# A change to a kernel

A Trainium2 kernel in raw Bass. Each change is traced through the code before it is run; then its result is given, and at the end why.

## The inputs

From the reference program:

~~~python
D_MODEL = 1024
BATCH = 1
SEQ = 256
DEPTH = 1
PLE_DIM = 256
D_FF = 2816
FFN_RES_WEIGHT = 0.5
NORM_EPS = 1e-6
Q_BLOCK = 128
MLA_HEADS = 8
MLA_NOPE = 64
MLA_ROPE = 32
MLA_QK = MLA_NOPE + MLA_ROPE
MLA_V = 64
Q_LORA = 384
KV_LORA = 256
ROPE_BASE = 10000.0
SB_HEADS = 8
SB_HEAD_DIM = 64
SB_WIDTH = SB_HEADS * SB_HEAD_DIM
MLA_WIDTH = MLA_HEADS * MLA_V
COL_CQ = Q_LORA
COL_CKV = KV_LORA
COL_KROPE = MLA_ROPE
COL_SB = 3 * SB_WIDTH
COL_GATES = 2 * D_MODEL
IN_COLS = COL_CQ + COL_CKV + COL_KROPE + COL_SB + COL_GATES
SPLITS = list(np.cumsum([COL_CQ, COL_CKV, COL_KROPE, COL_SB])[:])
DEPTH_2 = 2
N_A_LAYERS = DEPTH_2 // 2
N_B_LAYERS = DEPTH_2 - N_A_LAYERS
N_HEADS = 16
HEAD_DIM = 64
N_KV_GROUPS = 4
HEADS_PER_GROUP = N_HEADS // N_KV_GROUPS
D_FF_2 = 4 * D_MODEL
CONV_WIDTH = 3
CMP_BLOCK = 32
CMP_STRIDE = 16
SEL_BLOCK = 64
SEL_TOP_N = 16
WINDOW = 512
PHI_HIDDEN = 256
N_BUCKETS = 32
MAX_DISTANCE = 128
EPS = 1e-6
NEG_INF = -1e30
FORCED_SCORE = 1e9
def setup_inputs(seed=0):
    out = dict(first_inputs(seed))
    for name, value in second_inputs(seed + 1).items():
        if name != "x":
            out[name + "_2"] = value
    return out
def setup_inputs(seed=0):
    import zlib
    import numpy as np
    out = dict(_drawn_inputs(seed))
    spreads = {}
    factors = {'ffn1_norm': 5.319,
     'mix_norm': 4.787,
     'q_latent_norm': 8.0,
     'kv_latent_norm': 8.0,
     'q_head_norm': 8.0,
     'k_head_norm': 8.0,
     'ffn2_norm': 16.116,
     'ple_norm': 200.0,
     'kv_norm_2': 10.466,
     'cmp_pe_k_2': 200.0,
     'cmp_pe_v_2': 155.781,
     'rel_bias_2': 9.742,
     'norm_mix_2': 3.404,
     'norm_mlp_2': 8.0,
     'p': 5.334,
     'w_ple_gate': 7.445,
     'w_ple_proj': 5.198}
    for name, (base, spread) in spreads.items():
        noise = np.random.default_rng([zlib.crc32(name.encode()), seed]).standard_normal(out[name].shape)
        drawn = base * np.exp(spread * noise) if base else spread * noise
        out[name] = __import__('jax').numpy.asarray(drawn.astype(out[name].dtype))
    for name, factor in factors.items():
        out[name] = (out[name] * factor).astype(out[name].dtype)
    return out
~~~

## The kernel

This version passes the check below. Parts that the changes do not touch are left out, as marked.

~~~python
from contextlib import ExitStack
import numpy as np
import concourse.bass as bass
from concourse import mybir
F32 = mybir.dt.float32
F32R = mybir.dt.float32r
BF16 = mybir.dt.bfloat16
I32 = mybir.dt.int32
ALU = mybir.AluOpType
ACT = mybir.ActivationFunctionType
AX = mybir.AxisListType
P = 128
S = 256
D = 1024
KT = D // P
# ... lines 16 to 19 left out
RING = 3
CH = 2048
HEADS, NOPE, ROPE = 8, 64, 32
QK = NOPE + ROPE
NCMP = S // 16 - 1
NVALID0 = 7
G_HEADS = 16
PAIRS = G_HEADS // 2
LINE = 384
SKEW = LINE + 1
UPDATES = 4
# ... lines 31 to 37 stand in the diff
    C[_name] = _at
    _at += _n
# ... lines 40 to 47 stand in the diff
           ("blk_v", 1), ("o_nsa", 4), ("mlp1", 4)]
PC, NP, _at = {}, {}, 0
for _name, _n in _pieces:
    PC[_name], NP[_name] = _at, _n
    _at += _n
_small = [("ffn1", 8), ("mix", 8), ("c_q", 3), ("c_kv", 2), ("ffn2", 8), ("ple", 8), ("mix0", 8),
          ("mlp0", 8), ("kv", 8), ("mix1", 8), ("mlp1", 8), ("final", 8), ("conv_w", 24),
# ... lines 55 to 62 left out
CN, _at = {}, 0
for _name, _n in _const:
    CN[_name] = _at
    _at += _n
N_CONST = _at
ACC, TURN, SUMS = 0, 4, 7
# ... lines 69 to 89 left out
class Steps:
    def __init__(self, eng, sem):
        self.eng, self.sem, self.n = eng, sem, 0
    def inc(self, ins):
        ins.then_inc(self.sem, 1)
        self.n = self.n + 1
    def wait(self):
        self.eng.wait_ge(self.sem, self.n)
    def done(self, ins):
        self.inc(ins)
        self.wait()
def program(nc, x_t, p_t, positions, weights, small, consts, rel_bias, bias_rows, bias_skew, out):
    with ExitStack() as ctx:
        def sb(name, shape, dt=F32):
            return ctx.enter_context(nc.sbuf_tensor(name, shape, dt))
        def sem(name):
            return ctx.enter_context(nc.semaphore(name))
        bank = ctx.enter_context(nc.psum_tensor("bank", [P, 8, 512], F32))
        raw = sb("raw", [P, RING, CH])
        w_hl = sb("w_hl", [P, RING, 2, CH], F32R)
        w_hi, w_lo = w_hl[:, :, 0, :], w_hl[:, :, 1, :]
        h = sb("h", [P, KT, S])
# ... lines 112 to 127 stand in the diff
        t_ab = sb("t_ab", [P, 2, S])
        r_lat = sb("r_lat", [P, 2, S])
        r_tok = sb("r_tok", [P, 2, 2])
        t_m = sb("t_m", [P, S])
        sv = sb("sv", [P, 2, 512])
        mv = sb("mv", [P, 2, 512])
        par = sb("par", [P, N_SMALL])
        con = sb("con", [P, N_CONST])
        ones = sb("ones", [P, P])
        zeros = sb("zeros", [P, 512], BF16)
# ... lines 138 to 142 left out
        raw_landed = [sem(f"raw_landed{i}") for i in range(RING)]
        hi_split, lo_split, chunk_used = sem("hi_split"), sem("lo_split"), sem("chunk_used")
        first_hi, first_lo = sem("first_hi"), sem("first_lo")
        x_in, small_in, con_in, relb_in, pos_in, p_in = (
            sem("x_in"), sem("small_in"), sem("con_in"), sem("relb_in"), sem("pos_in"), sem("p_in"))
        setup = sem("setup")
        sq_ready, ss_ready, ms_ready, r0_ready = sem("sq_ready"), sem("ss_ready"), sem("ms_ready"), sem("r0_ready")
        op_hi, op_lo = sem("op_hi"), sem("op_lo")
        second_out, sig_in = sem("second_out"), sem("sig_in")
        ffn_sig, hid_full, hid_hi, hid_lo = sem("ffn_sig"), sem("hid_full"), sem("hid_hi"), sem("hid_lo")
        acc_ready, h_upd, drained = sem("acc_ready"), sem("h_upd"), sem("drained")
        dve_step, act_step = sem("dve_step"), sem("act_step")
        ab_ready, sum_ready, r_ready, rt_mm, conv_full = (
            sem("ab_ready"), sem("sum_ready"), sem("r_ready"), sem("rt_mm"), sem("conv_full"))
        rope_ang, rope_sin = sem("rope_ang"), sem("rope_sin")
        sv_done, qk_raw, ss_head = sem("sv_done"), sem("qk_raw"), sem("ss_head")
        rq_mm, rq_done = sem("rq_mm"), sem("rq_done")
        r_head, bc_ready, normed, rot_ready, rope_cos, roped = (
            sem("r_head"), sem("bc_ready"), sem("normed"), sem("rot_ready"), sem("rope_cos"), sem("roped"))
        m_scores, m_max, m_exp, m_prob, m_pt, m_ptc, m_pv = (
            sem("m_scores"), sem("m_max"), sem("m_exp"), sem("m_prob"), sem("m_pt"), sem("m_ptc"), sem("m_pv"))
        s_z, s_abs, s_min, s_ln, s_l, s_e, s_x, s_a, s_pv = (
            sem("s_z"), sem("s_abs"), sem("s_min"), sem("s_ln"), sem("s_l"), sem("s_e"), sem("s_x"), sem("s_a"),
            sem("s_pv"))
        merged_done = sem("merged_done")
        ple_sig = sem("ple_sig")
        bias_ready, bias_out, bias_in = sem("bias_ready"), sem("bias_out"), sem("bias_in")
        bias_mm = sem("bias_mm")
        gates_done, ple_raw, g_raw = sem("gates_done"), sem("ple_raw"), sem("g_raw")
        kv_done, blk_ready = sem("kv_done"), sem("blk_ready")
        phi_t = sem("phi_t")
# ... lines 174 to 180 stand in the diff
            sem("n_scores"), sem("n_max"), sem("n_exp"), sem("n_pt"), sem("n_ptc"), sem("n_ptd"),
            sem("n_pv"))
        y_ready, stored = sem("y_ready"), sem("stored")
        def col(name, i=0, n=1):
            return par[:, SM[name] + i:SM[name] + i + n]
        def cst(name, n, i=0):
            return con[:, CN[name] + i:CN[name] + i + n]
        ident = cst("ident", P)
        flat = lambda t: t[:, :, :].rearrange("p a b -> p (a b)")
        x_flat, sq_flat, y_flat = flat(x_f), flat(sq), flat(y_f)
        x_hlf = x_hl[:, :, :, :].rearrange("p a b c -> p (a b c)")
        x_hf, x_lf = x_hlf[:, 0:KT * S], x_hlf[:, KT * S:2 * KT * S]
        two = lambda ap: ap.rearrange("p (a b) -> p a b", a=2)
        r_two = r_sb[:, :].rearrange("p (a b) -> p a b", a=1).to_broadcast([P, 2, S])
# ... lines 195 to 199 left out
        v_cmp = mv[:, 0, 0:64]
        c_stat = mv[:, 1, 160:288].rearrange("p (a q h) -> p a q h", a=4, q=2)
        k_cmp = mv[:, 1, 0:64].rearrange("p (j e n) -> p j e n", j=2, e=2)
        nsa_g = mv[:, 1, 64:160].rearrange("p (a b) -> p a b", a=2)
        cmp_hid = sv[:, 0, 0:240].rearrange("p (w k n) -> p w k n", w=2, k=2)
# ... lines 205 to 212 stand in the diff
        c_t = y_flat[:, 1024:2048]
        c_n = (NVALID0, NCMP)
        cos_part = (v_pad[64:96, :, 0:S], t_ab[64:96, :, :])
# ... lines 216 to 219 left out
        n_q, n_ks, n_kw, n_vs, n_vw = heads[:, 0:8, :], heads[:, 8:10, :], heads[:, 10:12, :], heads[:, 12:14, :], heads[:, 14:16, :]
# ... lines 221 to 225 left out
        def n_scaled(eng, t, q):
            ap, n = (n_own[t % 3], 128) if q == 0 else (n_far[t % 3], 256)
            ap = ap.rearrange("p (e b n) -> p e b n", e=2, b=2)
            fac = n_stat[t % 3][:, 3, q, :, :].rearrange("p e (b n) -> p e b n", n=1).to_broadcast([P, 2, 2, n])
# ... lines 230 to 251 left out
        def _(pool):
# ... lines 253 to 258 left out
            def low(stage):
                b = HID[stage]
                for j in range(UPS[stage]):
                    pool.wait_ge(hid_hi, b + j + 1)
                    if stage in ("ffn1", "ffn2"):
                        at, src = slice(j, j + 1), hid_f[:, 0:1, :]
                    else:
                        at, src = slice(2 * j, 2 * j + 2), hid_f[:, :, :]
# ... lines 267 to 278 left out
            nc.gpsimd.memset(v_pad[:, :, 0:2], 0.0).then_inc(setup, 1)
# ... lines 280 to 282 left out
            pool.dma_start(bass.AP(tensor=bias_skew, offset=0, ap=[[P * SKEW, G_HEADS], [SKEW, P], [1, LINE]]),
                           bass.AP(tensor=bias_rows, offset=0, ap=[[LINE, G_HEADS], [0, P], [1, LINE]])
# ... lines 285 to 289 left out
            low("ffn2")
            low("mlp0")
            pool.wait_ge(chunk_used, C["mlp0"] + 2 * MF)
            toeplitz = bass.AP(tensor=bias_skew, offset=P - 1, ap=[[LINE, P], [P * SKEW, G_HEADS], [1, S]])
            pool.dma_start(gate_or_bias[:, :, :], toeplitz).then_inc(bias_in, 16)
            pool.wait_ge(bias_in, 16)
            pool.wait_ge(op_lo, PC["blk_v"] + 1)
            nc.gpsimd.memset(y_flat[:, 0:1024], 0.0).then_inc(setup, 1)
            for t in range(PAIRS):
                pool.wait_ge(n_fac, t + 1)
                n_scaled(nc.gpsimd, t, 0).then_inc(n_own_done, 1)
                n_scaled(nc.gpsimd, t, 1).then_inc(n_far_done, 1)
            low("mlp1")
        @block.scalar
        def _(act):
            st = Steps(act, act_step)
            def split(c, s, turn):
                act.wait_ge(raw_landed[s], 16 * turn)
                nc.scalar.activation(w_hi[:, s, :], raw[:, s, :], ACT.Copy).then_inc(hi_split, 1)
            def nxt(c):
                if c + RING < N_CHUNKS:
                    act.wait_ge(chunk_used, c + 1)
                    split(c + RING, c % RING, (c + RING) // RING + 1)
# ... lines 313 to 319 left out
            def hi(dst, src, full_sem=None, full_value=None, free=None):
                if full_sem is not None:
                    act.wait_ge(full_sem, full_value)
                if free is not None:
                    act.wait_ge(chunk_used, free)
                nc.scalar.activation(dst, src, ACT.Copy).then_inc(op_hi, 1)
# ... lines 326 to 507 left out
            def conv_turn(i):
# ... lines 509 to 512 left out
                nc.scalar.activation(y_h[:, bass.ds(i * 2, 2), :], y_f[:, bass.ds(i * 2, 2), :], ACT.Copy).then_inc(op_hi, 1)
# ... lines 514 to 521 left out
            ups("mlp0")
            downs("mlp0", "kv", x_h)
            c = C["kv_raw"]
# ... lines 525 to 539 stand in the diff
                    act.wait_ge(phi_hid, 1)
                nc.scalar.activation(t_exp[0:60, :], bank[0:60, PHI_BANK[w], 0:256], ACT.Sigmoid).then_inc(phi_sig, 1)
            phi_gate(0)
            nxt(C["phi"] + 1)
            nxt(C["phi"] + 2)
            phi_gate(1)
            nc.scalar.preload_act_table_set("natural_log_exp_and_others")
            nxt(C["phi"] + 3)
            def n_exps(k):
                act.wait_ge(n_max, k + 1)
# ... lines 550 to 556 stand in the diff
                if t >= 2:
                    act.wait_ge(n_pv, t - 1)
                if e == 0:
# ... lines 560 to 584 stand in the diff
            hi(y_h[:, 6:8, :], two(bank[:, 1, :]), n_pv, PAIRS)
            w = C["nsa_out"]
            norm("mlp1", x_h, w, (w, w + 1, w + 2), w + 3)
# ... lines 588 to 590 left out
        def _(dve):
# ... lines 592 to 596 left out
            def nxt(c):
                if c + RING < N_CHUNKS:
                    split(c % RING, c + RING + 1)
# ... lines 600 to 605 left out
            def lo(dst, src, hi_part):
                made[0] += 1
                dve.wait_ge(op_hi, made[0])
                V.tensor_tensor(dst, src, hi_part.bitcast(F32), ALU.subtract).then_inc(op_lo, 1)
            def rsqrt(name, ss, rows=slice(0, P), width=D, r_out=None, last=None):
# ... lines 611 to 616 left out
                ins = V.scalar_tensor_tensor(out=r_out, in0=t_a[rows, :], scalar=1.5, in1=t_exp[rows, :],
# ... lines 618 to 622 left out
            def gained_lo(dst, src, hi_part, name, a, b):
                made[0] += 1
                dve.wait_ge(op_hi, made[0])
                for t in range(a, b):
                    ins = V.scalar_tensor_tensor(out=dst[:, t - a, :], in0=src[:, t - a, :], scalar=col(name, t),
# ... lines 628 to 949 left out
            def conv_turn(i):
                st.n = i * 8 + n
                for j in range(2):
# ... lines 953 to 957 left out
                    for k in range(3):
                        tap = 2 - k
                        w = par[:, bass.ds(i * 2 + (SM["conv_w"] + 8 * tap + j), 1)]
                        src = v_pad[:, j, tap:tap + S]
# ... lines 962 to 969 left out
                V.tensor_tensor(t_ab[:, :, :], two(bank[:, TURN + 2, :]), r_two, ALU.mult).then_inc(drained, 1)
# ... lines 971 to 973 left out
                dve.wait_ge(op_hi, i + (PC["conv"] + 1))
                V.tensor_tensor(y_l[:, bass.ds(i * 2, 2), :], y_f[:, bass.ds(i * 2, 2), :],
                                y_h[:, bass.ds(i * 2, 2), :].bitcast(F32), ALU.subtract).then_inc(op_lo, 1)
# ... lines 977 to 985 left out
            factor("mlp0")
            st.done(V.tensor_tensor(t_b[:, :], r_sb[:, :], r_sb[:, :], ALU.mult))
            ups("mlp0")
# ... lines 989 to 1028 stand in the diff
                                       scalar=0.125, in1=r_two, op0=ALU.mult, op1=ALU.mult).then_inc(q_done, 1)
# ... lines 1030 to 1045 stand in the diff
                                ALU.mult).then_inc(phi_hid, 1)
            phi_silu(0)
            nxt(C["phi"] + 1)
            nxt(C["phi"] + 2)
            phi_silu(1)
            dve.wait_ge(bias_in, 16)
            def n_tops(k):
                t, e, ns = k // 2, k % 2, n_stat[k // 2 % 3]
                bias = gate_or_bias[:, NSA_ORDER[k], :]
                dve.wait_ge(n_scores, k + 1)
                if t >= 3:
                    dve.wait_ge(n_pt, 2 * (t - 2))
                a, b = bank[:, 2 + e, :], bank[:, 4, 256 * e:256 * e + 256]
                for m, (dst, src) in enumerate(zip(n_parts(k), (a[:, 0:256], a[:, 256:512], b[:, 0:128],
# ... lines 1060 to 1069 stand in the diff
                                                                        at % 12:at % 12 + 2]
                dve.wait_ge(n_exp, 8 * t + 8)
                V.reciprocal(ns[:, 3], ns[:, 2]).then_inc(n_rec, 1)
                dve.wait_ge(n_rec, t + 1)
                V.tensor_tensor(ns[:, 3], ns[:, 3], g, ALU.mult).then_inc(n_fac, 1)
            def n_copies(t):
                dve.wait_ge(n_pt, 2 * t + 2)
                if t >= 2:
                    dve.wait_ge(n_pv, t - 1)
# ... lines 1079 to 1108 stand in the diff
            dve.wait_ge(setup, 6)
            for q in range(2):
                c = c_p[:, q, :, :, 0:c_n[q]]
                first = (159, 31)[q]
                bs = gate_or_bias[:, :, first:256:16].rearrange("p (g t) n -> p t g n", g=4)
                src = bank[:, q, :].rearrange("p (t g n) -> p t g n", t=4, g=4)[:, :, :, 0:c_n[q]]
                st.done(V.tensor_tensor(c, src, bs, ALU.add))
# ... lines 1116 to 1144 stand in the diff
            lo(y_l[:, 6:8, :], two(bank[:, 1, :]), y_h[:, 6:8, :])
            project_out("nsa_out", "mlp1", x_h, x_l)
            factor("mlp1")
            st.done(V.tensor_tensor(t_b[:, :], r_sb[:, :], r_sb[:, :], ALU.mult))
# ... lines 1149 to 1151 left out
            for t in range(KT):
                ins = V.scalar_tensor_tensor(out=x_f[:, t, :], in0=h[:, t, :], scalar=col("final", t),
# ... lines 1154 to 1157 left out
        def _(pe):
            mm = nc.tensor.matmul
            def product(out_, s, c, m, x, start, stop, **kw):
                mm(out_, w_hi[:, s, c:c + m], x[:, 0, :], start=start, stop=False, **kw)
                mm(out_, w_hi[:, s, c:c + m], x[:, 1, :], start=False, stop=False, **kw)
                return mm(out_, w_lo[:, s, c:c + m], x[:, 0, :], start=False, stop=stop, **kw)
# ... lines 1164 to 1167 left out
            def arrived(count):
                pe.wait_ge(lo_split, count)
            def pair(s, bk, x, pieces=None):
                if pieces is None:
                    for t in range(2):
                        for k in range(KT):
                            last = product(bank[:, bk, t * S:(t + 1) * S], s, k * 256 + t * P, P, x[:, k, :, :],
# ... lines 1175 to 1177 left out
                for p in range(n):
                    pe.wait_ge(op_lo, PC[pieces] + p + 1)
                    for t in range(2):
                        for k in range(KT // n * p, KT // n * (p + 1)):
                            last = product(bank[:, bk, t * S:(t + 1) * S], s, k * 256 + t * P, P, x[:, k, :, :],
                                           k == 0 and t == 0, k == KT - 1, skip_group_check=True)
                return last
            def up(s, slot, x, pieces=None, first=False):
                if pieces is None:
                    for t in range(2):
                        for k in range(KT):
                            last = wide(bank[:, 2 * slot + t, :], s, k * 256 + t * P, P, x[:, k, :, :], k == 0,
# ... lines 1190 to 1192 left out
                for p in range(n):
# ... lines 1194 to 1199 left out
                    for t in range(2):
                        for k in range(KT // n * p, KT // n * (p + 1)):
                            last = wide(bank[:, 2 * slot + t, :], s, k * 256 + t * P, P, x[:, k, :, :], k == 0,
                                        k == KT - 1)
                return last
            def tokens(s, bk, width, kts, x, base, first, last_):
                for t in range(2):
                    for n, k in enumerate(kts):
                        tok = slice(t * P, t * P + P)
                        c = base + n * width if isinstance(base, int) else base[n]
                        o = bk(t)
                        a, b = x[:, k, 0, tok], x[:, k, 1, tok]
                        wh, wl = w_hi[:, s, c:c + width], w_lo[:, s, c:c + width]
                        kw = dict(skip_group_check=True)
                        mm(o, a, wh, start=first and n == 0, stop=False, **kw)
                        mm(o, a, wl, start=False, stop=False, **kw)
                        ins = mm(o, b, wh, start=False, stop=last_ and n == len(kts) - 1, **kw)
                return ins
# ... lines 1218 to 1396 left out
            for half in range(2):
                for w in range(2):
# ... lines 1399 to 1401 left out
                    for o in range(4):
                        dst = bank[:, 4 * half + 2 * w + o // 2, (o % 2) * S:(o % 2) * S + S]
                        for k in range(4):
                            last = product(dst, c % RING, k * 512 + o * P, P, y_hl[:, 4 * w + k, :, :], k == 0, k == 3)
# ... lines 1406 to 1412 left out
            for o in range(KT):
                for k in range(2):
                    last = product(bank[:, 4 + o // 2, (o % 2) * S:(o % 2) * S + S], C["ple_proj"] % RING,
                                   k * D + o * P, P, x_hl[:, k, :, :], k == 0, k == 1)
            last.then_inc(chunk_used, 1)
            for j in range(1, 4):
# ... lines 1419 to 1421 left out
                pair(PLE_GATE[j] % RING, j, y_hl).then_inc(chunk_used, 1)
            c = C["conv_in"]
            for j in range(3):
                arrived(c + j + 1)
                pair((c + j) % RING, TURN + j, x_hl, "mix0" if j == 0 else None).then_inc(chunk_used, 1)
                if j == 0:
                    sum_squares(7)
            with pe.Fori(1, 4) as i:
                for j in range(3):
                    arrived(i * 3 + (c + j + 1))
                    pe.wait_ge(drained, i * 3 + (DRAIN["conv"] + j - 2))
                    pair((c + j) % RING, TURN + j, x_hl).then_inc(chunk_used, 1)
            project("conv_out", range(4), y_hl, "conv")
            feed_forward("mlp0", x_hl, 8)
            project("kv_raw", [TURN], x_hl, "kv")
            sum_squares(9)
            c = C["kv_raw"] + 1
            arrived(c + 1)
# ... lines 1440 to 1450 stand in the diff
                c = NSA_Q[j]
                arrived(c + 1)
                pair(c % RING, NSA_Q_BANK[j], y_hl, "mix1" if j == 0 else None).then_inc(chunk_used, 1)
            def n_score(t):
                if t >= 1:
                    pe.wait_ge(n_max, 2 * t)
                j = t // 4
                def piece(e, o, tok, keys):
                    r = slice(64 * e, 64 * e + 64)
                    return mm(o, n_q[r, t, tok], heads[r, keys[0], keys[1]], start=True, stop=True, **kw)
                q0, q1 = slice(0, 128), slice(128, 256)
                sel, win = (8 + j, slice(0, 256)), (10 + j, slice(0, 256))
                near = (slice(8 + j, 12, 2), slice(0, 128))
                piece(0, bank[:, 4, 0:256], q0, near).then_inc(n_near, 1)
                piece(1, bank[:, 3, 0:256], q1, sel)
                piece(0, bank[:, 2, 0:256], q1, sel)
                piece(1, bank[:, 3, 256:512], q1, win)
                piece(0, bank[:, 2, 256:512], q1, win).then_inc(n_scores, 1)
                pe.wait_ge(n_near, t + 1)
                piece(1, bank[:, 4, 256:512], q0, near).then_inc(n_scores, 1)
            def n_turn(t):
                for e in range(2):
# ... lines 1473 to 1484 left out
                    T(b[:, 128:256], w1[:, 128:256], ident).then_inc(n_pt, 1)
            def n_out(t):
                pe.wait_ge(n_ptc, t + 1)
                pe.wait_ge(n_ptd, t + 1)
                pe.wait_ge(n_ptx, t + 1)
                if t >= 4 and t % 2 == 0:
                    pe.wait_ge(op_lo, PC["o_nsa"] + t // 2 - 1)
                for part in range(5):
                    for e in range(2):
# ... lines 1494 to 1497 left out
                        if part == 0:
                            mm(o, n_vs[:, 0, cols], nt[:, 0:256], start=True, stop=False, **kw)
                        elif part == 1:
                            mm(o, n_vw[:, 0, cols], nt[:, 256:512], start=False, stop=False, **kw)
                        elif part == 2:
                            mm(o, v_cmp[own, :], c_t[own, (t % 4) * S:(t % 4) * S + S], start=False, stop=False, **kw)
                        elif part == 3:
                            mm(o[:, 128:256], n_vs[:, 1, cols], nt[:, 512:640], start=False, stop=False, **kw)
# ... lines 1506 to 1539 stand in the diff
            for g in range(4):
# ... lines 1541 to 1556 stand in the diff
                at = (t % 4) * 128 + (t // 4) * 64
                for q in range(2):
# ... lines 1559 to 1570 stand in the diff
                            at = (i % 2) * S + q * P
# ... lines 1572 to 1577 stand in the diff
            pe.wait_ge(op_lo, PC["o_nsa"] + 3)
            project("nsa_out", range(4), y_hl, "o_nsa")
            feed_forward("mlp1", x_hl, 10)
            sum_squares(11)
NSA_ORDER = [(2 * (t // 4) + e) * 4 + t % 4 for t in range(8) for e in range(2)]
def make_constants():
    c = np.zeros((P, N_CONST), np.float32)
# ... lines 1585 to 1611 left out
def pack_weights(w):
    chunks = []
    def add(a):
        a = a.reshape(P, -1)
        n = -(-a.shape[1] // CH) * CH
        a = np.concatenate([a, np.zeros((P, n - a.shape[1]), np.float32)], 1)
        chunks.extend(a[:, k:k + CH] for k in range(0, n, CH))
    def rows(a, kt=None):
        return a.reshape(-1, P, a.shape[1]).transpose(1, 0, 2)
# ... lines 1621 to 1643 left out
    kv = w["w_kv_up"][0].reshape(256, 8, 2, 64)
    add(rows(kv.transpose(0, 2, 1, 3).reshape(256, 1024)))
    pairs(w_in[:, 2208:])
    for half in range(2):
# ... lines 1648 to 1653 left out
    add(rows(w["w_ple_proj"][0]))
    pairs(gate[:, 256:])
    a_in = w["a_w_in_2"][0]
    tile = lambda k, t: a_in[:, k * D + t * P:k * D + t * P + P]
    for i in range(4):
        for a, b in ((tile(1, 2 * i), tile(2, 2 * i)), (tile(1, 2 * i + 1), tile(2, 2 * i + 1)),
                     (tile(0, 2 * i), tile(0, 2 * i + 1))):
# ... lines 1661 to 1675 stand in the diff
    assert out.shape == (N_CHUNKS, P, CH), out.shape
    return out
def pack_small(w):
    s = np.zeros((P, N_SMALL), np.float32)
    s_cols = lambda v: v.reshape(-1, P).T
# ... lines 1681 to 1718 left out
~~~

## The check

Each version is built for the chip and then run in the instruction-level simulator with its race detector on. The run must end, and the outputs must be finite and agree with the reference within bounds. A version can fail by a data race, a semaphore race, a deadlock, NaN or inf, wrong values, a read of memory that it has not written, or a refusal by the build. The simulator fills memory that was never written with NaN and refuses most reads of bytes that still belong to an earlier tile.

## Change 1, to the kernel above

~~~diff
--- before.py
+++ after.py
@@ -31,7 +31,7 @@
 _sizes = [("ffn1", FF + FF // 2), ("latent", 3), ("sb_q", 2), ("sb_k", 2), ("sb_v", 2), ("q_up", 2),
           ("kv_up", 1), ("gates", 8), ("branch", 4), ("w_out", 4), ("ffn2", FF + FF // 2),
           ("ple_gate0", 1), ("ple_proj", 1), ("ple_gate", 3), ("conv_in", 12), ("conv_out", 4), ("mlp0", 2 * MF),
-          ("kv_raw", 2), ("k_att", 2), ("v_att", 2), ("nsa_q0", 1), ("nsa_gate", 1), ("phi", 4), ("nsa_q", 3),
+          ("kv_raw", 2), ("k_att", 2), ("nsa_q0", 1), ("nsa_gate", 1), ("phi", 4), ("nsa_q", 3), ("v_att", 2),
           ("nsa_out", 4), ("mlp1", 2 * MF)]
 C, _at = {}, 0
 for _name, _n in _sizes:
@@ -40,8 +40,8 @@
 N_CHUNKS = _at
 assert N_CHUNKS % RING == 0
 NSA_Q = [C["nsa_q0"]] + [C["nsa_q"] + j for j in range(3)]
-NSA_Q_BANK = (6, 7, 6, 0)
-PHI_BANK = (5, 0)
+NSA_Q_BANK = (3, 6, 7, 5)
+PHI_BANK = (1, 4)
 PLE_GATE = [C["ple_gate0"]] + [C["ple_gate"] + j for j in range(3)]
 _pieces = [("ffn1", 4), ("mix", 8), ("c_q", 2), ("c_kv", 1), ("o", 4), ("merged", 4), ("ffn2", 4), ("p", 1),
            ("ple", 8), ("mix0", 4), ("conv", 4), ("mlp0", 4), ("kv", 8), ("mix1", 4), ("blk_k", 1),
@@ -112,16 +112,19 @@
         x_at = nc.sbuf_base
         x_hl = sb("x_hl", [P, KT, 2, S], F32R)
         nsa_t = nc.alloc_sbuf_tensor_at("nsa_t", [P, 2, 2, 768], F32, offset=x_at)
-        nsa_p = nc.alloc_sbuf_tensor_at("nsa_p", [P, 4, S], F32, offset=x_at + 2 * 2 * 768 * 4)
+        nsa_p = nc.alloc_sbuf_tensor_at("nsa_p", [P, 2, S], F32, offset=x_at + 2 * 2 * 768 * 4)
         over = nc.sbuf_base
         gate_or_bias = sb("gate_or_bias", [P, 16, S])
         heads = sb("heads", [P, 16, S])
+        f_at = nc.sbuf_base
         x_f, y_f = sb("x_f", [P, KT, S]), sb("y_f", [P, KT, S])
+        blk_h = nc.alloc_sbuf_tensor_at("blk_h", [P, 2, 1024], F32R, offset=f_at)
         y_hl = sb("y_hl", [P, KT, 2, S], F32R)
         hidden = nc.alloc_sbuf_tensor_at("hidden", [P, 2 * MF, 2, S], F32R, offset=over)
         second = sb("second", [P, 2, 2, S])
         x_h, x_l = x_hl[:, :, 0, :], x_hl[:, :, 1, :]
         y_h, y_l = y_hl[:, :, 0, :], y_hl[:, :, 1, :]
+        blk_l = nc.alloc_sbuf_tensor_at("blk_l", [P, 2, 1024], F32R, offset=nc.sbuf_base)
         sq = sb("sq", [P, KT, S])
         hid_f = sb("hid_f", [P, 2, S])
         t_exp, t_a, t_b, r_sb = sb("t_exp", [P, S]), sb("t_a", [P, S]), sb("t_b", [P, S]), sb("r_sb", [P, S])
@@ -174,7 +177,7 @@
         phi_sig, phi_hid, phi_mm, cmp_done = sem("phi_sig"), sem("phi_hid"), sem("phi_mm"), sem("cmp_done")
         q_done, g_sig = sem("q_done"), sem("g_sig")
         n_rec, n_fac, n_own_done, n_far_done = sem("n_rec"), sem("n_fac"), sem("n_own_done"), sem("n_far_done")
-        n_near, n_ptx = sem("n_near"), sem("n_ptx")
+        n_near, n_ptx, g_tr, v_done = sem("n_near"), sem("n_ptx"), sem("g_tr"), sem("v_done")
         c_scores, c_sub, c_exp, c_prob, c_pt, c_ptc = (
             sem("c_scores"), sem("c_sub"), sem("c_exp"), sem("c_prob"), sem("c_pt"), sem("c_ptc"))
         n_scores, n_max, n_exp, n_pt, n_ptc, n_ptd, n_pv = (
@@ -205,8 +208,7 @@
         phi_h = sv[0:60, 1, :].rearrange("p (w n) -> p w n", w=2)
         second_flat = second[:, :, :, :].rearrange("p a b c -> p (a b c)")
         n_far = [x_flat[:, 0:1024], x_flat[:, 1024:2048], second_flat]
-        n_own = [flat(t_ab), nsa_p[:, 0:2, :].rearrange("p a b -> p (a b)"),
-                 nsa_p[:, 2:4, :].rearrange("p a b -> p (a b)")]
+        n_own = [flat(t_ab), flat(hid_f), flat(nsa_p)]
         n_stat = [stat[:, 32 * i:32 * i + 32].rearrange("p (m q e b) -> p m q e b", m=4, q=2, e=2)
                   for i in range(3)]
         c_p = y_flat[:, 0:1024].rearrange("p (q t g n) -> p q t g n", q=2, t=4, g=4)
@@ -525,15 +527,17 @@
             nxt(c)
             for j in range(4):
                 gained_hi(y_h[:, 2 * j:2 * j + 2, :], h[:, 2 * j:2 * j + 2, :], "mix1", 2 * j, 2 * j + 2)
-            for j in range(1, 6):
-                nxt(c + j)
-            hi(x_hf[:, 0:960], y_flat[:, 0:960], blk_ready, 4, C["nsa_q0"])
-            hi(x_hf[:, 960:1920], y_flat[:, 960:1920], blk_ready, 8)
+            nxt(c + 1)
+            for j in range(2):
+                nxt(C["k_att"] + j)
+            hi(blk_h[:, 0, 0:960], y_flat[:, 0:960], blk_ready, 4)
             nxt(C["nsa_q0"])
-            act.wait_ge(g_raw, 1)
-            nc.scalar.activation(nsa_g[:, :, :], nsa_g[:, :, :], ACT.Sigmoid).then_inc(g_sig, 1)
+            hi(blk_h[:, 1, 0:960], y_flat[:, 960:1920], blk_ready, 8)
             nxt(C["nsa_gate"])
             nxt(C["phi"])
+            act.wait_ge(g_tr, 1)
+            nc.scalar.activation(nsa_g[:, :, :], bank[:, 5, 0:96].rearrange("p (a b) -> p a b", a=2),
+                                 ACT.Sigmoid).then_inc(g_sig, 1)
             def phi_gate(w):
                 act.wait_ge(chunk_used, C["phi"] + 2 * w + 2)
                 if w == 1:
@@ -550,7 +554,7 @@
                 ns = n_stat[k // 2 % 3]
                 for m, ap in enumerate(n_parts(k)):
                     q, e, b = 1 - m // 2, k % 2, m % 2
-                    nc.scalar.activation(ap, ap, ACT.Exp, bias=ns[:, 1, q, e, b:b + 1],
+                    nc.scalar.activation(ap, ap, ACT.Exp, scale=-1.0, bias=ns[:, 1, q, e, b:b + 1],
                                          accum_out=ns[:, 2, q, e, b:b + 1]).then_inc(n_exp, 1)
             def n_copies(t, e):
                 act.wait_ge(n_pt, 2 * t + e + 1)
@@ -560,25 +564,34 @@
                     nc.scalar.activation(nsa_t[:, t % 2, 0, 0:512], bank[:, 5, :], ACT.Copy).then_inc(n_ptc, 1)
                 elif t % 2 == 0:
                     nc.scalar.activation(nsa_t[:, t % 2, :, 512:768], two(bank[:, 7, :]), ACT.Copy).then_inc(n_ptx, 1)
+            def v_in(w):
+                act.wait_ge(chunk_used, C["v_att"] + w + 1)
+                for t in range(2):
+                    nc.scalar.activation((n_vs, n_vw)[w][:, t, :], bank[:, 6 + w, t * 256:t * 256 + 256], ACT.Copy,
+                                         scale=r_tok[:, 0, t:t + 1]).then_inc(v_done, 1)
+            for j in range(1, 4):
+                nxt(NSA_Q[j])
             n_exps(0)
             n_exps(1)
-            nxt(NSA_Q[1])
-            n_exps(2)
-            n_exps(3)
-            nxt(NSA_Q[2])
+            v_in(0)
             for q in range(2):
                 c = c_p[:, q, :, :, 0:c_n[q]]
                 act.wait_ge(c_sub, q + 1)
                 nc.scalar.activation(c, c, ACT.Exp).then_inc(c_exp, 1)
+            n_exps(2)
+            n_exps(3)
+            nxt(C["v_att"])
+            v_in(1)
             for t in range(2, PAIRS + 2):
                 for e in range(2):
                     if t < PAIRS:
                         n_exps(2 * t + e)
                     n_copies(t - 2, e)
-                if t == 3:
+                if t == 2:
                     act.wait_ge(c_pt, 1)
                     nc.scalar.activation(c_t[:, 512:1024], bank[:, 1, :], ACT.Copy).then_inc(c_ptc, 1)
-                    nxt(NSA_Q[3])
+                if t == 4:
+                    nxt(C["v_att"] + 1)
                 if t in (5, 7, 9):
                     m = (t - 5) // 2
                     hi(y_h[:, 2 * m:2 * m + 2, :], two(bank[:, m % 2, :]), n_pv, 2 * m + 2)
@@ -989,40 +1002,39 @@
             downs("mlp0", 1.0, "kv", x_h, x_l)
             rsqrt("kv", bank[:, SUMS, 0:S], r_out=r_sb[:, :], last=r_ready)
             dve.wait_ge(r_ready, 2)
-            for w in range(2):
+            kv_f = (t_ab, hid_f)
+            def raw_in(w):
                 dve.wait_ge(chunk_used, C["kv_raw"] + w + 1)
-                if w == 1:
-                    dve.wait_ge(blk_ready, 4)
-                V.tensor_tensor(t_ab[:, :, :], two(bank[:, TURN + w, :]), r_two, ALU.mult).then_inc(kv_done, 1)
+                V.tensor_tensor(kv_f[w][:, :, :], two(bank[:, TURN + w, :]), r_two, ALU.mult).then_inc(kv_done, 1)
+            def blocks(w, halves):
                 dve.wait_ge(kv_done, w + 1)
                 pe = col("pe_k" if w == 0 else "pe_v", 0, 16)
-                for half in range(2):
+                for half in halves:
                     for e in range(2):
                         rows = slice(64 * half, 64 * half + 64)
-                        src = t_ab[64 * e:64 * e + 64, :, :].rearrange("p a (n l) -> p l a n", l=16)
+                        src = kv_f[w][64 * e:64 * e + 64, :, :].rearrange("p a (n l) -> p l a n", l=16)
                         dst = y_flat[rows, 960 * w:960 * w + 960].rearrange("p (l g n) -> p l g n", l=16, g=4)
                         for t in range(2):
                             ins = V.tensor_tensor(dst[:, :, 2 * t + e, :], src[:, :, t, half:half + NCMP],
                                                   pe[rows, :].rearrange("p (l n) -> p l n", n=1).to_broadcast([64, 16, NCMP]),
                                                   ALU.add)
                         ins.then_inc(blk_ready, 1)
+            def keys_in(w):
+                dve.wait_ge(chunk_used, C["k_att"] + w + 1)
+                V.tensor_tensor((n_ks, n_kw)[w], two(bank[:, (6, 0)[w], :]), r_two, ALU.mult).then_inc(kv_done, 1)
+            for w in range(2):
+                raw_in(w)
                 nxt(C["kv_raw"] + w)
                 for j in range(2 * w, 2 * w + 2):
                     operand_piece("mix1", y_h, y_l, j)
             for w in range(2):
-                dve.wait_ge(chunk_used, C["k_att"] + w + 1)
-                V.tensor_tensor((n_ks, n_kw)[w], two(bank[:, (6, 0)[w], :]), r_two, ALU.mult).then_inc(kv_done, 1)
+                keys_in(w)
                 nxt(C["k_att"] + w)
+                blocks(0, (w,))
             dve.wait_ge(rt_mm, 2)
             st.done(V.tensor_copy(r_tok[:, 0, :], bank[:, SUMS, 0:256:128]))
-            for w in range(2):
-                dve.wait_ge(chunk_used, C["v_att"] + w + 1)
-                for t in range(2):
-                    V.tensor_scalar((n_vs, n_vw)[w][:, t, :], bank[:, (1, 2)[w], t * 256:t * 256 + 256],
-                                    r_tok[:, 0, t:t + 1], None, ALU.mult).then_inc(kv_done, 1)
-                nxt(C["v_att"] + w)
-            lo(x_lf[:, 0:960], y_flat[:, 0:960], x_hf[:, 0:960])
-            lo(x_lf[:, 960:1920], y_flat[:, 960:1920], x_hf[:, 960:1920])
+            lo(blk_l[:, 0, 0:960], y_flat[:, 0:960], blk_h[:, 0, 0:960])
+            blocks(1, (0, 1))
             def query(j):
                 dve.wait_ge(chunk_used, NSA_Q[j] + 1)
                 V.scalar_tensor_tensor(out=n_q[:, 2 * j:2 * j + 2, :], in0=two(bank[:, NSA_Q_BANK[j], :]),
@@ -1030,16 +1042,14 @@
             query(0)
             nxt(NSA_Q[0])
             dve.wait_ge(chunk_used, C["nsa_gate"] + 1)
-            for t in range(2):
-                ins = V.tensor_scalar(nsa_g[:, t, :], bank[:, 7, t * 48:t * 48 + 48], r_tok[:, 0, t:t + 1], None,
-                                      ALU.mult)
-            ins.then_inc(g_raw, 1)
+            V.tensor_tensor(t_a[0:48, :], bank[0:48, 2, 0:S], r_sb[0:48, :], ALU.mult).then_inc(g_raw, 1)
             nxt(C["nsa_gate"])
+            lo(blk_l[:, 1, 0:960], y_flat[:, 960:1920], blk_h[:, 1, 0:960])
+            nxt(C["phi"])
             dve.wait_ge(g_sig, 1)
             g0 = nsa_g[:, 0, 0:48:3]
             st.done(V.tensor_scalar(g0, g0, cst("has_any", 1), None, ALU.mult))
             V.memset(mv[:, 1, 0:64], 0.0)
-            nxt(C["phi"])
             def phi_silu(w):
                 dve.wait_ge(phi_sig, w + 1)
                 V.tensor_tensor(phi_h[:, w, :], bank[0:60, PHI_BANK[w], 0:256], t_exp[0:60, :],
@@ -1060,10 +1070,9 @@
                                                                 b[:, 128:256]))):
                     if m == 2:
                         dve.wait_ge(n_scores, 2 * t + 2)
-                    st.inc(V.tensor_tensor_reduce(dst, src, bias if m < 2 else bias[:, 128:256], 1.0, -3e38,
-                                                  ALU.add, ALU.max, ns[:, 0, 1 - m // 2, e, m % 2:m % 2 + 1]))
-                st.wait()
-                V.tensor_scalar(ns[:, 1, :, e, :], ns[:, 0, :, e, :], -1.0, None, ALU.mult).then_inc(n_max, 1)
+                    ins = V.tensor_tensor_reduce(dst, src, bias if m < 2 else bias[:, 128:256], -1.0, 3e38,
+                                                 ALU.add, ALU.min, ns[:, 1, 1 - m // 2, e, m % 2:m % 2 + 1])
+                ins.then_inc(n_max, 1)
             def n_factors(t):
                 ns, at = n_stat[t % 3], 3 * NSA_ORDER[2 * t] + 1
                 g = nsa_g[:, :, :].rearrange("p q (e x) -> p q e x", e=4)[:, :, 2 * (t // 4):2 * (t // 4) + 2,
@@ -1079,30 +1088,28 @@
                 V.tensor_copy(nsa_t[:, t % 2, 1, 0:512], bank[:, 6, :]).then_inc(n_ptd, 1)
                 if t % 2 == 1:
                     V.tensor_copy(nsa_t[:, t % 2, :, 512:768], two(bank[:, 7, :])).then_inc(n_ptx, 1)
-            n_tops(0)
-            n_tops(1)
             nxt(C["phi"] + 3)
+            dve.wait_ge(phi_t, 1)
+            V.tensor_copy(sv[:, 0, 0:240], bank[:, 0, 0:240]).then_inc(phi_hid, 1)
             query(1)
-            dve.wait_ge(phi_t, 1)
-            V.tensor_copy(sv[:, 0, 0:240], bank[:, 1, 0:240]).then_inc(phi_hid, 1)
-            n_factors(0)
             nxt(NSA_Q[1])
+            query(2)
             dve.wait_ge(phi_mm, 1)
             for e in range(2):
                 rows = slice(64 * e, 64 * e + 64)
-                src = bank[rows, 1, 256:288].rearrange("p (a b) -> p a b", a=2)
+                src = bank[rows, 0, 256:288].rearrange("p (a b) -> p a b", a=2)
                 ins = V.tensor_copy(k_cmp[rows, :, e, 0:NCMP], src[:, :, 0:NCMP])
             ins.then_inc(cmp_done, 1)
             for g in range(4):
                 rows = slice(32 * g, 32 * g + NCMP)
-                ins = V.tensor_copy(v_cmp[rows, :], bank[rows, 1, 320:384])
+                ins = V.tensor_copy(v_cmp[rows, :], bank[rows, 0, 320:384])
             ins.then_inc(cmp_done, 1)
-            query(2)
-            n_tops(2)
-            n_tops(3)
             nxt(NSA_Q[2])
-            n_factors(1)
             query(3)
+            n_tops(0)
+            n_tops(1)
+            nxt(NSA_Q[3])
+            n_factors(0)
             c_max, c_sum, c_rec, c_fac = (c_stat[:, m, :, :] for m in range(4))
             by_head = lambda ap: ap.rearrange("p (t g) -> p t g", t=4)
             dve.wait_ge(c_scores, 1)
@@ -1116,29 +1123,32 @@
                 st.done(V.tensor_reduce(by_head(c_max[:, q, :]), c, AX.X, ALU.max))
                 mx = c_max[:, q, :].rearrange("p (t g n) -> p t g n", t=4, n=1).to_broadcast([P, 4, 4, c_n[q]])
                 V.tensor_tensor(c, c, mx, ALU.subtract).then_inc(c_sub, 1)
+            n_tops(2)
+            n_tops(3)
+            dve.wait_ge(c_exp, 2)
+            for q in range(2):
+                c = c_p[:, q, :, :, 0:c_n[q]]
+                st.done(V.tensor_reduce(by_head(c_sum[:, q, :]), c, AX.X, ALU.add))
+            st.done(V.reciprocal(c_rec, c_sum))
+            for q in range(2):
+                g0 = nsa_g[:, q, 0:48:3].rearrange("p (g t) -> p t g", g=4)
+                st.done(V.tensor_tensor(by_head(c_fac[:, q, :]), by_head(c_rec[:, q, :]), g0, ALU.mult))
+                c = c_p[:, q, :, :, 0:c_n[q]]
+                fac = c_fac[:, q, :].rearrange("p (t g n) -> p t g n", t=4, n=1).to_broadcast([P, 4, 4, c_n[q]])
+                V.tensor_tensor(c, c, fac, ALU.mult).then_inc(c_prob, 1)
+            nxt(C["v_att"])
             for t in range(2, PAIRS + 2):
                 if t < PAIRS:
                     n_tops(2 * t)
                     n_tops(2 * t + 1)
+                if t - 1 < PAIRS:
+                    n_factors(t - 1)
                 n_copies(t - 2)
-                if t < PAIRS:
-                    n_factors(t)
                 if t == 2:
-                    dve.wait_ge(c_exp, 2)
-                    for q in range(2):
-                        c = c_p[:, q, :, :, 0:c_n[q]]
-                        st.done(V.tensor_reduce(by_head(c_sum[:, q, :]), c, AX.X, ALU.add))
-                    st.done(V.reciprocal(c_rec, c_sum))
-                    for q in range(2):
-                        g0 = nsa_g[:, q, 0:48:3].rearrange("p (g t) -> p t g", g=4)
-                        st.done(V.tensor_tensor(by_head(c_fac[:, q, :]), by_head(c_rec[:, q, :]), g0, ALU.mult))
-                        c = c_p[:, q, :, :, 0:c_n[q]]
-                        fac = c_fac[:, q, :].rearrange("p (t g n) -> p t g n", t=4, n=1).to_broadcast([P, 4, 4, c_n[q]])
-                        V.tensor_tensor(c, c, fac, ALU.mult).then_inc(c_prob, 1)
-                if t == 3:
                     dve.wait_ge(c_pt, 1)
                     V.tensor_copy(c_t[:, 0:512], bank[:, 0, :]).then_inc(c_ptc, 1)
-                    nxt(NSA_Q[3])
+                if t == 4:
+                    nxt(C["v_att"] + 1)
                 if t in (5, 7, 9):
                     m = (t - 5) // 2
                     lo(y_l[:, 2 * m:2 * m + 2, :], two(bank[:, m % 2, :]), y_h[:, 2 * m:2 * m + 2, :])
@@ -1440,11 +1450,6 @@
             pair(c % RING, TURN + 1, x_hl).then_inc(chunk_used, 1)
             project("k_att", [6, 0], x_hl, None)
             transposed_factors(2, r_sb)
-            for w in range(2):
-                c = C["v_att"] + w
-                arrived(c + 1)
-                tokens(c % RING, lambda t: bank[:, 1 + w, t * 256:t * 256 + 256], 256, range(KT), x_hl, 0, True,
-                       True).then_inc(chunk_used, 1)
             T = nc.tensor.transpose
             kw = dict(skip_group_check=True)
             def query(j):
@@ -1506,34 +1511,37 @@
                         else:
                             ins = mm(o[:, 128:256], n_vw[:, 1, cols], nt[:, 640:768], start=False, stop=True, **kw)
                 ins.then_inc(n_pv, 1)
-            pe.wait_ge(kv_done, 3)
             query(0)
-            pe.wait_ge(kv_done, 5)
-            arrived(C["nsa_gate"] + 1)
-            tokens(C["nsa_gate"] % RING, lambda t: bank[:, 7, t * 48:t * 48 + 48], 48, range(KT), y_hl, 0,
-                   True, True).then_inc(chunk_used, 1)
-            pe.wait_ge(op_lo, PC["blk_v"] + 1)
-            pe.wait_ge(kv_done, 8)
+            c = C["nsa_gate"]
+            arrived(c + 1)
+            for k in range(KT):
+                last = product(bank[:, 2, 0:S], c % RING, k * P, P, y_hl[:, k, :, :], k == 0, k == KT - 1)
+            last.then_inc(chunk_used, 1)
             for w in range(2):
                 for half in range(2):
                     c = C["phi"] + 2 * w + half
                     arrived(c + 1)
+                    if half == 0:
+                        pe.wait_ge(op_lo, PC["blk_k"] + w + 1)
                     for l in range(8):
-                        a, o = 960 * w + (8 * half + l) * 60, bank[0:120, PHI_BANK[w], 0:256]
+                        a, o = (8 * half + l) * 60, bank[0:120, PHI_BANK[w], 0:256]
                         wh, wl = (t[:, c % RING, l * 256:l * 256 + 256] for t in (w_hi, w_lo))
-                        mm(o, x_hf[:, a:a + 120], wh, start=half == 0 and l == 0, stop=False)
-                        mm(o, x_hf[:, a:a + 120], wl, start=False, stop=False)
-                        last = mm(o, x_lf[:, a:a + 120], wh, start=False, stop=half == 1 and l == 7)
+                        mm(o, blk_h[:, w, a:a + 120], wh, start=half == 0 and l == 0, stop=False)
+                        mm(o, blk_h[:, w, a:a + 120], wl, start=False, stop=False)
+                        last = mm(o, blk_l[:, w, a:a + 120], wh, start=False, stop=half == 1 and l == 7)
                     last.then_inc(chunk_used, 1)
-            pe.wait_ge(q_done, 1)
-            n_score(0)
-            pe.wait_ge(g_raw, 1)
+                if w == 0:
+                    pe.wait_ge(g_raw, 1)
+                    for t in range(2):
+                        ins = T(bank[:, 5, 48 * t:48 * t + 48], t_a[0:48, P * t:P * t + P],
+                                con[0:48, CN["ident"]:CN["ident"] + 48])
+                    ins.then_inc(g_tr, 1)
             query(1)
             for w in range(2):
                 pe.wait_ge(phi_hid, w + 1)
                 for k in range(2):
                     at = 120 * w + 60 * k
-                    ins = T(bank[:, 1, at:at + 60], phi_h[:, w, P * k:P * k + P], con[0:60, CN["ident"]:CN["ident"] + 60])
+                    ins = T(bank[:, 0, at:at + 60], phi_h[:, w, P * k:P * k + P], con[0:60, CN["ident"]:CN["ident"] + 60])
             ins.then_inc(phi_t, 1)
             query(2)
             pe.wait_ge(phi_hid, 3)
@@ -1541,16 +1549,25 @@
                 e = g % 2
                 for k in range(2):
                     at = 256 + (g // 2) * 16
-                    mm(bank[64 * e:64 * e + 64, 1, at:at + NCMP],
+                    mm(bank[64 * e:64 * e + 64, 0, at:at + NCMP],
                        col("phi_k2", k * 64, 64), cmp_hid[:, 0, k, g * NCMP:(g + 1) * NCMP],
                        start=k == 0, stop=k == 1, **kw)
             for g in range(4):
                 for k in range(2):
-                    ins = mm(bank[32 * g:32 * g + NCMP, 1, 320:384], cmp_hid[:, 1, k, g * NCMP:(g + 1) * NCMP],
+                    ins = mm(bank[32 * g:32 * g + NCMP, 0, 320:384], cmp_hid[:, 1, k, g * NCMP:(g + 1) * NCMP],
                              col("phi_v2", k * 64, 64), start=k == 0, stop=k == 1, **kw)
             ins.then_inc(phi_mm, 1)
-            n_score(1)
+            pe.wait_ge(g_sig, 1)
             query(3)
+            pe.wait_ge(q_done, 1)
+            n_score(0)
+            def value(w):
+                c = C["v_att"] + w
+                arrived(c + 1)
+                tokens(c % RING, lambda t: bank[:, 6 + w, t * 256:t * 256 + 256], 256, range(KT), x_hl, 0, True,
+                       True).then_inc(chunk_used, 1)
+            pe.wait_ge(q_done, 3)
+            value(0)
             pe.wait_ge(q_done, 4)
             pe.wait_ge(cmp_done, 2)
             for t in range(KT):
@@ -1559,12 +1576,16 @@
                     o = bank[:, q, at:at + 64].rearrange("p (e n) -> p e n", e=2)[:, :, 0:c_n[q]]
                     ins = mm(o, n_q[:, t, P * q:P * q + P], k_cmp[:, t // 4, :, 0:c_n[q]], start=True, stop=True)
             ins.then_inc(c_scores, 1)
+            n_score(1)
+            value(1)
             for t in range(2, PAIRS + 3):
                 if t < PAIRS:
                     n_score(t)
+                if t == 2:
+                    pe.wait_ge(v_done, 4)
                 if t - 2 < PAIRS:
                     n_turn(t - 2)
-                if t == 3:
+                if t == 2:
                     for q in range(2):
                         pe.wait_ge(c_prob, q + 1)
                         for i in range(4):
@@ -1572,6 +1593,7 @@
                             ins = T(bank[:, i // 2, at:at + P],
                                     y_flat[:, 512 * q + 128 * i:512 * q + 128 * i + 128], ident)
                     ins.then_inc(c_pt, 1)
+                if t == 3:
                     pe.wait_ge(c_ptc, 2)
                 if t >= 3:
                     n_out(t - 3)
@@ -1661,15 +1683,18 @@
             add(rows(np.concatenate([a, b], 1)))
     pairs(w["a_w_out_2"][0])
     mlp(w["mlp_w1_2"][0], w["mlp_w2_2"][0])
-    for k in (0, 1, 2, 4, 3, 5):
-        add(rows(w["w_kv_2"][:, 256 * k:256 * k + 256]))
+    kv = lambda k: rows(w["w_kv_2"][:, 256 * k:256 * k + 256])
+    for k in (0, 1, 2, 4):
+        add(kv(k))
     qg = w["b_w_qg_2"][0]
     q = qg[:, :D].reshape(D, 16, 64)[:, NSA_ORDER].reshape(D, D)
     pairs(q[:, 0:256])
-    add(rows(qg[:, D:]))
+    add(rows(np.concatenate([qg[:, D:], np.zeros((D, P - 48), np.float32)], 1)))
     for name in ("phi_k_w1_2", "phi_v_w1_2"):
         add(w[name].reshape(2, 16, 64, 256).transpose(0, 2, 1, 3).reshape(P, 16 * 256))
     pairs(q[:, 256:])
+    for k in (3, 5):
+        add(kv(k))
     pairs(w["b_w_o_2"][0].reshape(16, 64, D)[NSA_ORDER].reshape(D, D))
     mlp(w["mlp_w1_2"][1], w["mlp_w2_2"][1])
     out = np.stack(chunks)
~~~

### Trace

1. Hunks in order.
- `_sizes`: `v_att` moves behind `nsa_q`. With c = `C["kv_raw"]`: k_att c+2, nsa_q0 c+4, nsa_gate c+5, phi c+6..9, nsa_q c+10..12, v_att c+13, c+14.
- `NSA_Q_BANK` (3,6,7,5), `PHI_BANK` (1,4).
- `nsa_p` halved; `blk_h` (F32R) laid over `x_f`, `blk_l` over `sq`.
- New semaphores `g_tr`, `v_done`; `n_own[1]` becomes `hid_f`.
- ACT: `hi` into `blk_h`, sigmoid from bank 5, Exp with `scale=-1.0`, `v_in` from banks 6, 7, reordered `nxt`.
- DVE: `raw_in`, `blocks`, `keys_in`; gate product into `t_a[0:48]`; `n_tops` with min, its `st.inc`/`st.wait` removed; phi results from bank 0; compressed softmax moved forward.
- PE: gate into bank 2, transposes into bank 5, phi from `blk_h`/`blk_l`, `value(w)` late; waits on `kv_done` 3, 5, 8 removed.
- `pack_weights`: same order, gate padded to 128 columns.

2. Is the chunk ring consistent? PE consumes c+4 (query 0), c+5, c+6..9, c+10, c+11, c+12, then value c+13, c+14, which matches `_sizes` and the packing. ACT calls `nxt` for c, c+1, c+2, c+3, c+4, c+5, c+6, c+7, c+8, c+9, c+10..12, c+13, c+14. DVE has the same sequence, each once. ACT's `for j in range(1, 4): nxt(NSA_Q[j])` needs `chunk_used` c+13, the end of query(3). PE reaches query(3) after `phi_hid` 3 and `g_sig` 1, both issued ahead of those `nxt` calls on their engines or independent of them. `nsa_out` chunk c+17 is split at t == 4, before `project` needs it. No cycle forms here.

3. Are `op_hi`/`op_lo` counts intact? Order stays mix1 ×4, blk_k, blk_v. PE waits `PC["blk_k"] + w + 1`, the two `lo` calls. `blk_ready` 4 comes after `blocks(0,(0,))` and `blocks(0,(1,))`, two each; 8 after `blocks(1,(0,1))`. ACT's second `hi` precedes `nxt(c+5)`; DVE's `blocks(1, ...)` precedes `query(0)`, so it needs nothing later. `blocks(1)` waits `kv_done` 2, which `raw_in(1)` gives for `hid_f`. Counts agree.

4. Do the phi matmuls read unwritten bytes? At half 1, l 7: a = 15·60 = 900, read 900:1020 of a 1024 row, written only 0:960. `blk_h[:, 0]` covers `x_f` elements 0..1023, `blk_h[:, 1]` 1024..2047; the tails 960:1020 hold earlier contents and feed output rows 60..119, which `bank[0:60, ...]` never reads. `sq` has been written by the earlier norms. The writers of `x_f` before this point are left out, so the tail stays undecided rather than a finding. `x_f` is 8 KiB, exactly `blk_h`, so `y_f` is not overlapped.

5. Are the PSUM banks free when rewritten? Bank 5: `pair(c % RING, TURN + 1, ...)` is read by `raw_in(1)`, which precedes the `g_raw` instruction on DVE; the transposes wait `g_raw` 1. Query(3) into bank 5 waits `g_sig` 1. Bank 4 (phi w=1), bank 6 (query 1) and bank 0 (transposes): their DVE readers `raw_in(0)`, `keys_in(0)`, `keys_in(1)` precede the `lo` that gives `PC["blk_k"]+1`. Bank 7 (query 2): the `r_tok` copy is under `st.done`, before the same `lo`. `n_score(0)` writes banks 4, 3, 2: `phi_hid` 3 covers bank 4, `q_done` 1 bank 3, `g_raw` bank 2. `value(0)` into bank 6 waits `q_done` 3, which also frees bank 7 for `value(1)`. `n_turn(0)` waits `v_done` 4. Each has its line.

6. Is `t_a` safe? The write follows the kv `rsqrt`, closed by `dve.wait_ge(r_ready, 2)`. PE reads under `g_raw`. Operands `bank[0:48, 2]` (PSUM) and `r_sb[0:48]` (SBUF) give one PSUM input, legal.

7. Is the new softmax arithmetic equal? dst = −(score + bias), accumulator min = −max. Exp computes exp(−dst + min) = exp(s − max). This matches the old result if the `-1.0` scales the elementwise output; the builder's meaning of that argument is not printed.

8. Does `n_max` still cover every write ACT reads? Before: three or four `st.inc`, `st.wait()`, then one instruction carrying `n_max`. Now `ins.then_inc(n_max, 1)` sits on the last `tensor_tensor_reduce` only. For k = 0: m = 0..3 write `n_parts(0)` and `ns[:, 1, q, 0, b]`; ACT waits `n_max` 1. The Trainium skill, "PSUM — Partial Sum Buffer", states that the VectorE queue is strict FIFO and that an increment attached to an engine instruction fires on its completion, so m = 0..2 precede m = 3. The Trainium skill, "VectorE: DVE Perf Modes", warns that an op with an accumulator output is two instructions; which of them carries the increment is not printed. The old `st.inc` relied on that same attachment before reading `ns[:, 0]`, but this alone does not settle it; the point stays open.

9. Did the removed `kv_done` waits order `n_ks`, `n_kw`? `keys_in` precedes `lo(blk_l[:, 0])`, which PE waits on before `n_score(0)`. That ordering rests on DVE FIFO completion. `n_vs`/`n_vw` come under `v_done` 4 before `n_out(0)`. ACT's read of `r_tok` in `v_in(0)` follows `blk_ready` 8, issued after the `st.done` copy.

10. Do the score buffers collide with the new aliases? `n_far[0]` and `n_far[1]` are `x_flat`, now under `blk_h`. `n_tops(0)` waits `n_scores` 1, after all phi matmuls on PE. `n_own[0]` = `t_ab` and `n_own[1]` = `hid_f` were last read by `blocks`; later waits on `op_hi` and `blk_ready`-derived counts lie between. `nsa_p` and `nsa_t` lie over `x_hl`, which `value(1)` now reads late. `nsa_p` is first written by `n_tops(4)`, waiting `n_scores` 5 from `n_score(2)`, issued after `value(1)`. `nsa_t` copies wait `n_pt`, from `n_turn(0)`, later still. Matmuls complete in program order, so both close.

11. Does the main loop deadlock or race? PE: `n_score(1)` waits `n_max` 2 (DVE `n_tops(1)`, after query(3)); `v_done` 4 needs ACT past `n_exps(3)`, which needs `n_tops(3)`, whose own waits need only `n_score(1)`. `n_turn(0)` needs `n_factors(0)` and Pool. At t = 2 DVE runs `n_tops(4,5)`, `n_factors(1)` (`n_exp` 16), `n_copies(0)` (`n_pt` 2), then `c_pt` 1; `c_prob` was issued earlier. The transposes into banks 0, 1 follow `c_prob`, which follows the reads of the c scores. At t = 5, `n_tops(10)` rewrites `n_stat[2]` after `n_pt` 6, which follows the scaling of pair 2. Last trips: `n_factors(7)` at t = 8, `n_copies(7)` at t = 9, `n_out(7)` at t = 10. The waits inside `n_turn` are left out.

12. Other neighbours. Pool's memset of `y_flat[:, 0:1024]` waits `op_lo` `PC["blk_v"]+1`, after both `hi` and `lo` reads. `V.memset(mv[:, 1, 0:64])` touches bytes apart from `nsa_g` at 64:160. The c-score matmuls into banks 0, 1 wait `cmp_done` 2, and bank 1's phi readers finished under `phi_hid`.

13. Weighing. No printed line shows a certain fault. Open points: the tails of `blk_h`/`blk_l` under new names, and the single `n_max` increment covering accumulator writes. The riskiest new access is the write of `nsa_p` over `x_hl` while `value(1)` reads it, closed by `dve.wait_ge(n_scores, k + 1)` at k = 4. The forecast is a pass, with a race on the `n_tops` outputs or a refused tail read as the main alternatives.

Verdict before the run: it passes the check (chance of passing: 62 in 100).

### Result

The version read memory that it had not written, or went out of bounds.

~~~text
RuntimeError: Attempt to read data for sbuf tensor blk_h_51 (id: 16) accessed memory that's potentially conflicting with
  - hidden_52 (line 123, 
~~~

## Trying a fix

Step 4 found the `blk_h` tail 960:1020 that the 120-wide slices read; the refusal names `hidden`, likely its last writer, before the message is cut. Both tails need writes ordered before the PE reads. `blk_l` over `sq` has the same gap and is mended too.

~~~diff
--- before.py
+++ after.py
@@ -531,4 +531,6 @@
             for j in range(2):
                 nxt(C["k_att"] + j)
+            act.wait_ge(blk_ready, 4)
+            nc.scalar.activation(blk_h[:, :, 960:1020], two(y_flat[:, 0:120]), ACT.Copy)
             hi(blk_h[:, 0, 0:960], y_flat[:, 0:960], blk_ready, 4)
             nxt(C["nsa_q0"])
@@ -1034,4 +1036,6 @@
             dve.wait_ge(rt_mm, 2)
             st.done(V.tensor_copy(r_tok[:, 0, :], bank[:, SUMS, 0:256:128]))
+            dve.wait_ge(blk_ready, 4)
+            V.tensor_copy(blk_l[:, :, 960:1020], two(y_flat[:, 0:120]))
             lo(blk_l[:, 0, 0:960], y_flat[:, 0:960], blk_h[:, 0, 0:960])
             blocks(1, (0, 1))
~~~

Both tails now receive finite values from key blocks complete at `blk_ready` 4. Each write precedes an `op_hi` or `op_lo` increment on its own engine, so the existing PE wait covers it, and no count changes. They feed only output rows 60 to 119, which are discarded. The remaining risk is a second fault later, such as the accumulator writes under one `n_max`, or a detector that wants a direct increment on the tail writes. Chance of passing: 77 in 100.

The patched version passed the check.

The pass confirms that defined tails end the refusal; the patched version was not run on a chip. It cures the read: both tails hold finite values before the PE reads them, and no output changes. No part of the change is given up; ACT and DVE each gain one instruction and one wait, which only give defined values to columns whose products are discarded. The `blk_l` hunk was not tested alone.

## Why change 1 failed

The check refuses most reads of bytes that still belong to an earlier tile. The message names `blk_h` as the tensor read and `hidden` as the one in conflict, and the only bytes of `blk_h` that the PE reads and nothing writes under that name are the two tails 960:1020. The earlier kernel had the same overhang, but inside `x_hl`: one tail was the second block, the other likely the kv operand, both under one name.

Only the checker objects: by the Trainium skill, "TensorE: Matmul & The Clock Gate", a matmul computes `lhsT.T @ rhs`, so those columns reach no row that is used (chip not run).

The trace in hindsight. Step 4 computed the overhang correctly and then left it open: "The writers of `x_f` before this point are left out, so the tail stays undecided". It assumed that any earlier write to those bytes makes the read legal. The diff prints the writers of the new `blk_h`: two `hi` calls, both ending at 960. The allocation of `hidden` at `offset=over` was printed and never considered. "`sq` has been written by the earlier norms" is likely true, but it does not help `blk_l`: those writes were made under another name, and the `blk_l` tail would likely be refused next (not run). Step 13 ranked this read below a pass; its "No printed line shows a certain fault" is false, since the two `hi` calls and the read `blk_h[:, w, a:a + 120]` are all printed.

Step 8's "three or four `st.inc`" is four. Its open point, the single `n_max` increment, stands unchanged in the patched version, where the race detector raised nothing; that settles nothing about the chip.

To carry over. When an operand moves to a new tensor laid over older ones with `alloc_sbuf_tensor_at`, compare the widest range read, padding columns of the last trip included, with the ranges written under the new name. In a matmul operand, a gap whose bytes still belong to an older tensor is refused by the simulator even where the rows it feeds are never used.
